# A change to a kernel

A Trainium2 kernel in Tile for eight cores. Each change is traced through the code before it is run; then its result is given, and at the end why.

## The inputs

From the reference program:

~~~python
D_MODEL = 1024
BATCH = 1
SEQ = 512
DEPTH = 2
CHUNK = 64
EPS = 1e-6
ATT_HEAD_DIM = 64
ATT_Q_HEADS = 8
ATT_KV_HEADS = 2
ATT_GROUP = ATT_Q_HEADS // ATT_KV_HEADS
WINDOW = 128
SGU_BLOCK = 128
SGU_GROUPS = 8
SGU_GROUP_DIM = 64
SGU_WIDTH = SGU_GROUPS * SGU_GROUP_DIM
Q_W = ATT_Q_HEADS * ATT_HEAD_DIM
KV_W = ATT_KV_HEADS * ATT_HEAD_DIM
IN_W = Q_W + 2 * KV_W + 2 * SGU_WIDTH
MIX_W = Q_W + SGU_WIDTH
D_FF = 4 * D_MODEL
kernel_name = "hybrid_swa_sink_alibi_gmlp_block"
_drawn_inputs = setup_float32
def setup_float32(seed: int = 0) -> dict:
    key = jax.random.key(0)
    ks = jax.random.split(key, 12)
    f32 = jnp.float32
    x = jax.random.normal(ks[0], (BATCH, SEQ, D_MODEL), f32)
    norm_mix = 1.0 + 0.05 * jax.random.normal(ks[1], (DEPTH, D_MODEL), f32)
    w_in = jax.random.normal(ks[2], (DEPTH, D_MODEL, IN_W), f32) * D_MODEL ** -0.5
    sinks = 0.5 * jax.random.normal(ks[3], (DEPTH, ATT_Q_HEADS), f32)
    w_s = jax.random.normal(ks[4], (DEPTH, SGU_GROUPS, SGU_BLOCK, SGU_BLOCK), f32) * SGU_BLOCK ** -0.5
    b_s = 1.0 + 0.1 * jax.random.normal(ks[5], (DEPTH, SGU_GROUPS, SGU_BLOCK), f32)
    w_o = jax.random.normal(ks[6], (DEPTH, MIX_W, D_MODEL), f32) * MIX_W ** -0.5
    norm_ffn = 1.0 + 0.05 * jax.random.normal(ks[7], (DEPTH, D_MODEL), f32)
    w_up = jax.random.normal(ks[8], (DEPTH, D_MODEL, D_FF), f32) * D_MODEL ** -0.5
    w_down = jax.random.normal(ks[9], (DEPTH, D_FF, D_MODEL), f32) * D_FF ** -0.5
    norm_final = 1.0 + 0.05 * jax.random.normal(ks[10], (D_MODEL,), f32)
    return {"x": x, "norm_mix": norm_mix, "w_in": w_in, "sinks": sinks,
            "w_s": w_s, "b_s": b_s, "w_o": w_o, "norm_ffn": norm_ffn,
            "w_up": w_up, "w_down": w_down, "norm_final": norm_final}
def setup_float32(seed=0):
    import zlib
    import numpy as np
    out = dict(_drawn_inputs(seed))
    spreads = {}
    factors = {'sinks': 6.901}
    for name, (base, spread) in spreads.items():
        noise = np.random.default_rng([zlib.crc32(name.encode()), seed]).standard_normal(out[name].shape)
        drawn = base * np.exp(spread * noise) if base else spread * noise
        out[name] = __import__('jax').numpy.asarray(drawn.astype(out[name].dtype))
    for name, factor in factors.items():
        out[name] = (out[name] * factor).astype(out[name].dtype)
    return out
def setup_inputs():
    return {k: jnp.asarray(v).astype(jnp.bfloat16) for k, v in setup_float32(0).items()}
~~~

## The kernel

This version passes the check below.

~~~python
import numpy as np
import ml_dtypes
import concourse.bass as bass
from concourse import mybir
BF = mybir.dt.bfloat16
F32 = mybir.dt.float32
ALU = mybir.AluOpType
ACTF = mybir.ActivationFunctionType
AX = mybir.AxisListType
C8 = ("core_a", "core_b", "hbm")
NG = 4
F = 72
FS = 65
EPS = 1e-6
GC = 0.7978845608028654
def input_shard_spec():
    return {
        "x": (None, None, C8),
        "norm_mix": (None, C8),
        "norm_ffn": (None, C8),
        "norm_final": (C8,),
        "sinks": (None, C8),
        "w_s": (None, C8, None, None),
        "b_s": (None, C8, None),
        "w_o": (None, None, C8),
        "w_up": (None, None, C8),
        "w_down": (None, C8, None),
    }
def _bias_table():
    q = np.arange(64)[:, None]
    k = np.arange(128)[None, :]
    dist = np.abs(q + 64 - k).astype(np.float32)
    both = np.concatenate([np.concatenate([dist[:, 64:], dist[:, :64]], 1), dist], 0)
    tab = np.zeros((8, 128, 2, 128), np.float32)
    for h in range(8):
        b = -8.0 * (2.0 ** -(h + 1)) * both
        tab[h, :, 0] = b
        first = b.copy()
        first[0:64, 64:128] = -1e31
        tab[h, :, 1] = first
    return tab.reshape(8, 128, 256).astype(ml_dtypes.bfloat16)
class Bank:
    def __init__(self, dt):
        self.dt, self.t, self.idx = dt, None, None
class Op:
    __slots__ = ("fifo", "i", "durs", "fn", "r", "w", "alloc", "free", "g", "bias", "preds", "succs", "prio", "start",
                 "end", "eng", "after", "dma", "inst", "name", "ready")
class Graph:
    def __init__(self):
        self.ops, self.writers = [], {}
    def op(self, name, durs, fn, r=(), w=(), alloc=None, free=(), g=0, after=0.0, dma=0.0, fifo=False):
        o = Op()
        o.fifo = fifo
        durs = DUR.get(name, durs)
        o.i, o.name, o.durs, o.fn, o.r, o.w = len(self.ops), name, durs, fn, list(r), list(w)
        o.alloc, o.free, o.g, o.after, o.dma = alloc, list(free), g, after, dma
        o.inst, o.succs = None, []
        for k in o.w:
            self.writers.setdefault(k, []).append(o)
        self.ops.append(o)
        return o
    def link(self):
        for o in self.ops:
            o.preds = []
            for k in o.r:
                for p in self.writers[k]:
                    if p is not o:
                        o.preds.append(p)
                        p.succs.append(o)
    def schedule(self, stagger, weights):
        for o in reversed(self.ops):
            d = min(o.durs.values()) + (o.dma + 0.9 if o.dma else 0.15)
            o.prio = d + max((s.prio for s in o.succs), default=0.0)
        for o in self.ops:
            o.bias = o.prio - stagger * o.g + weights.get(o.name, 0.0) if o.name not in FIXED else FIXED[o.name]
        free = {"PE": 0.0, "ACT": 0.0, "DVE": 0.0, "POOL": 0.0, "SP": 0.0}
        dma_free, lanes = 0.0, []
        queue = [o for o in self.ops if o.fifo]
        head = {o.i: n for n, o in enumerate(queue)}
        nq = 0
        banks = [0.0] * 8
        missing = {o.i: len(o.preds) for o in self.ops}
        ready, order = [], []
        def arrive(o):
            o.ready = {}
            for e in o.durs:
                t = o.after
                for p in o.preds:
                    hop = 0.02 if p.dma else (0.06 if p.eng == e else (0.2 if p.eng == "PE" else 0.13))
                    t = max(t, p.end + hop)
                o.ready[e] = t
            ready.append(o)
        for o in self.ops:
            if not o.preds:
                arrive(o)
        while ready:
            best = None
            bank_t = min(banks)
            cand = []
            for o in ready:
                e_best = None
                if o.fifo and head[o.i] != nq:
                    continue
                for e, d in o.durs.items():
                    s = max(free[e], o.ready[e])
                    if o.alloc is not None:
                        s = max(s, bank_t)
                    if o.dma and e != "POOL" and len(lanes) >= 8:
                        s = max(s, lanes[-8])
                    if e_best is None or s + d < e_best[0]:
                        e_best = (s + d, s, e)
                cand.append((e_best[1], e_best[2], o))
            lo = min(c[0] for c in cand)
            best = max((c for c in cand if c[0] <= lo + 1e-9), key=lambda c: c[2].bias)
            s, e, o = best
            ready.remove(o)
            o.start, o.eng = s, e
            o.end = s + o.durs[e]
            free[e] = o.end
            if o.alloc is not None:
                b = max((i for i in range(8) if banks[i] <= s + 1e-9), key=lambda i: banks[i])
                o.alloc.idx = b
                banks[b] = 1e9
            for f in o.free:
                banks[f.idx] = o.end + 0.15
            if o.dma:
                ds = max(o.end + (0.45 if e == "POOL" else 0.65), dma_free)
                dma_free = ds + o.dma
                o.end = dma_free + (0.3 if e == "POOL" else 0.95)
                if e != "POOL":
                    lanes.append(o.end)
                if o.fifo:
                    nq += 1
            order.append(o)
            for q in o.succs:
                missing[q.i] -= 1
                if missing[q.i] == 0:
                    arrive(q)
        assert len(order) == len(self.ops)
        order.sort(key=lambda o: (o.start, o.i))
        return max(o.end for o in self.ops), order
DUR = {
    'add': {'DVE': 0.202},
    'bna': {'DVE': 0.075},
    'bns': {'DVE': 0.135},
    'dg': {'DVE': 0.163},
    'dnev': {'ACT': 0.478, 'DVE': 0.6},
    'evA': {'ACT': 0.304, 'DVE': 0.325},
    'evB': {'DVE': 0.258},
    'exp': {'ACT': 0.387},
    'fcp': {'DVE': 0.131, 'ACT': 0.16},
    'gate': {'DVE': 0.196},
    'gel': {'DVE': 0.202},
    'gin': {'DVE': 0.202},
    'hsq': {'ACT': 0.307, 'DVE': 0.202},
    'mev': {'DVE': 0.131, 'ACT': 0.16},
    'npay': {'DVE': 0.196, 'ACT': 0.293},
    'nsq': {'ACT': 0.2, 'DVE': 0.202},
    'osc': {'ACT': 0.198, 'DVE': 0.192},
    'ptev': {'ACT': 0.158, 'DVE': 0.131},
    'qkev': {'ACT': 0.264, 'DVE': 0.198},
    'rbev': {'ACT': 0.158, 'DVE': 0.198},
    'rl': {'DVE': 0.075},
    'rz': {'DVE': 0.335},
    'smax': {'DVE': 0.263},
    'st': {'DVE': 0.077},
    'tanh': {'ACT': 0.2},
    'usq': {'ACT': 0.251},
    'vn': {'DVE': 0.223},
    'vw': {'ACT': 0.147, 'DVE': 0.085, 'POOL': 0.176},
    'wst': {'DVE': 0.25},
    'x0': {'ACT': 0.158, 'DVE': 0.198},
    'trqk': {'PE': 0.14},
    'sc': {'PE': 0.16},
    'trp': {'PE': 0.07},
    'trm': {'PE': 0.07},
    'pv': {'PE': 0.1},
    'nst': {'PE': 0.04},
    'up': {'PE': 1.07},
    'dn': {'PE': 1.07},
    'inA': {'PE': 0.79},
    'inB': {'PE': 0.54},
    'wo': {'PE': 0.54},
    'sum': {'PE': 0.54},
}
FIXED = {"warm": -1e6, "lda": 1e3, "table": 500.0}
STAGGER = 1.0
WEIGHTS = {}
def kernel(tc, ins, outs):
    build(tc, ins, outs)
def build(tc, ins, outs):
    nc = tc.nc
    out = outs[0]
    G = Graph()
    SYNC = mybir.DependencyInfo(mybir.DependencyClass.Sync, mybir.DependencyReason.DATA)
    ET = mybir.EngineType
    import contextlib
    with contextlib.ExitStack() as es:
        kp = es.enter_context(tc.sbuf_pool(name="keep", bufs=1))
        pp = es.enter_context(tc.psum_pool(name="ps", bufs=1))
        def keep(shape, dt, name):
            return kp.tile(shape, dt, name=name, tag=name)
        def lazy(shape, dt, name, tag=None):
            box = []
            def get():
                if not box:
                    box.append(kp.tile(shape, dt, name=name, tag=tag or name))
                return box[0]
            return get
        def engine(o):
            return {"ACT": nc.scalar, "DVE": nc.vector, "POOL": nc.gpsimd, "PE": nc.tensor, "SP": nc.sync}[o.eng]
        XG = {(l, g): keep([128, 8, F], F32, f"xg{l}{g}") for l in range(3) for g in range(NG)}
        XF = {(l, g): keep([128, 8, F], F32, f"xf{l}{g}") for l in range(2) for g in range(NG)}
        MG = {(l, g): keep([128, 8, 128], BF, f"mg{l}{g}") for l in range(2) for g in range(NG)}
        RV = {(l, g): keep([128, 8, 128], BF, f"rv{l}{g}") for l in range(2) for g in range(NG)}
        W_IN = [keep([128, 8, 320], BF, f"win{l}") for l in range(2)]
        W_O = [keep([128, 8, 128], BF, f"wo{l}") for l in range(2)]
        W_UP = [keep([128, 8, 512], BF, f"wup{l}") for l in range(2)]
        W_DN = [keep([128, 4, 1024], BF, f"wdn{l}") for l in range(2)]
        xin = keep([128, NG, 128], BF, "xin")
        gm = keep([128, 2], BF, "gm")
        gf = keep([128, 2], BF, "gf")
        gl = keep([128, 1], BF, "gl")
        bias = keep([128, 2, 128], BF, "bias")
        sink = keep([128, 2], BF, "sink")
        wsl = keep([128, 2, 128], BF, "wsl")
        bsb = keep([128, 2], BF, "bsb")
        ident = keep([128, 128], BF, "ident")
        ones = keep([128, 128], BF, "ones")
        zeroT = keep([64, 64], BF, "zeroT")
        mhalf = keep([128, 1], F32, "mhalf")
        gm32 = keep([128, 2], F32, "gm32")
        gf32 = keep([128, 2], F32, "gf32")
        gl32 = keep([128, 1], F32, "gl32")
        bs32 = keep([128, 2], F32, "bs32")
        sk32 = keep([128, 2], F32, "sk32")
        WST = keep([128, 2, 128], BF, "wst")
        TSC = {(l, g): keep([128, 129], F32, f"tsc{l}{g}") for l in range(2) for g in range(NG)}
        btab = nc.inline_tensor(_bias_table(), name="alibi_bias")
        cc_box, sems, gates = [], [], []
        def PE(name, dur, fn, **kw):
            return G.op(name, {"PE": dur}, lambda o: fn(), **kw)
        def load(name, dma, dst, src, key, after=0.0, eng="SP"):
            def run(o):
                to, frm = dst, src
                if callable(src):
                    to, frm = src()
                    to = dst if to is None else to
                d = engine(o).dma_start(out=to, in_=frm)
                done = [q for q in gates if q.end <= o.start]
                if after > 0 and done:
                    gate = max(done, key=lambda q: q.end)
                    tc.add_manual_dep(d.ins, gate.inst.ins.name, SYNC, reason="load order")
                return d
            return G.op(name, {eng: {"ldp": 1.41, "ldd": 0.46}.get(name, 0.38)}, run, w=[key], after=after, dma=dma, fifo=eng == "SP")
        def send(name, dst, src_fn, key_in, key_out, g, cols=None, a2a=False):
            def run(o):
                cc, s = cc_box[0], sems.pop()
                if a2a:
                    inc = cc.remote_dma_broadcast_einops(dst[:], src_fn()[:], remote_sem=s, rearrange="R p S f -> S p R f")
                else:
                    d = dst[:] if cols is None else dst[:, :, 0:cols]
                    inc = cc.remote_dma_broadcast_einops(d, src_fn()[:], remote_sem=s, repeat="R p f -> S p R f")
                cc.wait_inc(s, inc, acquire=[dst[:]])
            return G.op(name, {"POOL": 0.06}, run, r=key_in, w=[key_out], g=g, dma=0.74)
        def win_segment(l, i, eng):
            pid = get_pid(eng)
            kvh = pid // 4
            src = ins["w_in"][l].rearrange("(k p) n -> p k n", p=128)
            off = (pid * 64, kvh * 64 + 512, kvh * 64 + 640, pid * 64 + 768, pid * 64 + 1280)[i]
            return W_IN[l][:, :, i * 64:(i + 1) * 64], src[:, :, bass.ds(off, 64)]
        def win_key(l, i):
            return ("winA", l) if i < 3 else ("winB", l)
        load("ld", 0.74, xin[:], ins["x"][0].rearrange("(n p) d -> p n d", p=128), "xin")
        pids = {}
        def get_pid(eng):
            if eng not in pids:
                pids[eng] = (nc.scalar if eng == "ACT" else nc.sync).partition_id()
            return pids[eng]
        load("lda", 0.11, gm[:], ins["norm_mix"].rearrange("l d -> d l"), "gm", eng="ACT")
        load("lda", 0.06, sink[:], ins["sinks"].rearrange("l o -> o l").to_broadcast([128, 2]), "sink", eng="ACT")
        G.op("table", {"ACT": 1.28}, lambda o: None, after=0.01)
        for i in range(5):
            load("ldp" if i == 0 else "ldd", 0.73, None, lambda i=i: win_segment(0, i, "SP"), win_key(0, i))
        load("ldd", 0.18, bias[:].rearrange("p a b -> p (a b)"),
             lambda: (None, btab[bass.ds(get_pid("SP"), 1)].rearrange("a p f -> p (a f)")), "bias")
        for name, dma, dst, src in (("wsl", 0.37, wsl, ins["w_s"].rearrange("l o i j -> i (l o) j")),
                                    ("bsb", 0.11, bsb, ins["b_s"].rearrange("l o i -> i (l o)")),
                                    ("gf", 0.11, gf, ins["norm_ffn"].rearrange("l d -> d l"))):
            load("ld", dma, dst[:], src, name, 4.5)
        def load_wo(l, after):
            for half in range(2):
                load("ld", 0.74, W_O[l][half * 64:(half + 1) * 64],
                     ins["w_o"][l][half * 512:(half + 1) * 512, :].rearrange("(k p) n -> p k n", p=64), ("wo", l),
                     after + half * 1.4 if after else 0.0)
        def load_wup(l, after, step=1.4):
            src = ins["w_up"][l].rearrange("(k p) n -> p k n", p=128)
            for i in range(4):
                load("ld", 0.77, W_UP[l][:, i * 2:i * 2 + 2], src[:, i * 2:i * 2 + 2], ("wup", l), after + step * i)
        def load_wdn(l, after, step=1.4):
            src = ins["w_down"][l].rearrange("(k p) n -> p k n", p=128)
            for i in range(4):
                load("ld", 0.77, W_DN[l][:, i], src[:, i], ("wdn", l), after + step * i)
        load_wo(0, 7.0)
        load_wup(0, 9.0, 1.0)
        load_wdn(0, 13.0, 1.2)
        load("ld", 0.06, gl[:], ins["norm_final"].rearrange("(d o) -> d o", o=1), "gl", 17.5)
        t = 18.0
        for i in range(5):
            load("ldp" if i == 0 else "ldd", 0.73, None, lambda i=i: win_segment(1, i, "SP"), win_key(1, i), t)
            t += 1.4
        load_wo(1, t)
        load_wup(1, t + 3)
        load_wdn(1, t + 9)
        def c_ident(o):
            nc.gpsimd.memset(ident[:], 0.0)
            return nc.gpsimd.affine_select(out=ident[:], in_=ident[:], compare_op=ALU.not_equal, fill=1.0, base=0,
                                           pattern=[[-1, 128]], channel_multiplier=1)
        G.op("c", {"POOL": 0.6}, c_ident, w=["ident"])
        def c_const(o):
            nc.vector.memset(ones[:], 1.0)
            nc.vector.memset(zeroT[:], 0.0)
            nc.vector.memset(mhalf[:], -0.5)
            for l in range(2):
                nc.vector.memset(WST[64:128, l, 0:64], 0.0)
        G.op("c", {"DVE": 0.6}, c_const, w=["ones", "zeroT", "mhalf", "wst_z"])
        wb = Bank(F32)
        def warm():
            for i in range(4):
                j = nc.tensor.matmul(wb.t[:, 0:128], lhsT=ones[:], rhs=ones[:], start=True, stop=True)
            return j
        for i in range(14):
            PE("warm", 0.43, warm, r=["ones"], w=["warm"], alloc=wb if i == 0 else None, free=[wb] if i == 13 else [])
        def castop(dst, src, kin, kout, after=0.0):
            G.op("cast", {"DVE": 0.07}, lambda o: nc.vector.tensor_copy(dst, src), r=[kin], w=[kout], after=after)
        castop(gm32[:], gm[:], "gm", "gm32")
        castop(gf32[:], gf[:], "gf", "gf32", 12.0)
        castop(gl32[:], gl[:], "gl", "gl32", 26.0)
        G.op("cast", {"DVE": 0.07}, lambda o: nc.vector.tensor_scalar(
            out=bs32[:], in0=bsb[:], scalar1=0.5, scalar2=None, op0=ALU.mult), r=["bsb"], w=["bs32"], after=11.5)
        def c_sink(o):
            nc.vector.tensor_scalar(out=sk32[:], in0=sink[:], scalar1=-1.0, scalar2=None, op0=ALU.mult)
            for l in range(2):
                for g in range(NG):
                    nc.vector.tensor_copy(TSC[l, g][:, 128:129], sk32[:, l:l + 1])
        G.op("c", {"DVE": 0.8}, c_sink, r=["sink"], w=["sk32"])
        for l in range(2):
            b = Bank(BF)
            PE("tr", 0.1, lambda b=b, l=l: nc.tensor.transpose(b.t[:, 0:128], wsl[:, l, :], ident[:]),
               r=["wsl", "ident"], w=[("wsp", l)], alloc=b, after=10.8)
            def wsc(o, b=b, l=l):
                nc.vector.tensor_scalar(out=WST[0:64, l, :], in0=b.t[0:64, 0:128], scalar1=0.5, scalar2=None, op0=ALU.mult)
                return nc.vector.tensor_scalar(out=WST[64:128, l, 64:128], in0=b.t[64:128, 64:128], scalar1=0.5,
                                               scalar2=None, op0=ALU.mult)
            G.op("wst", {"DVE": 0.3}, wsc, r=[("wsp", l), "wst_z"], w=[("wst", l)], free=[b])
        X = {}
        def pow_op(name, src, src_key, out_key, tag, g):
            r = lazy([128, 1], F32, tag)
            G.op(name, {"POOL": 0.51}, lambda o: nc.gpsimd.tensor_tensor(out=r()[:], in0=src()[:], in1=mhalf[:], op=ALU.pow),
                 r=[src_key, "mhalf"], w=[out_key], g=g)
            return r
        def mean_sq(tag, buf, key, g):
            st = lazy([128, 1], F32, tag)
            G.op("st", {"DVE": 0.08}, lambda o: nc.vector.tensor_reduce(
                out=st()[:], in_=buf[:, :, 64:65].rearrange("p r o -> p (r o)"), axis=AX.X, op=ALU.add),
                r=[key], w=[("st", tag)], g=g)
            return st
        def norm_send(x, xkey, gain, gkey, dst, okey, g, tag, final=False):
            sq = lazy([128, 128], BF, f"sq{tag}", f"sq{g}")
            pay = lazy([128, FS], F32, f"pay{tag}")
            b = Bank(F32)
            G.op("nsq", {"ACT": 0.21}, lambda o: nc.scalar.activation(sq()[:], x()[:], ACTF.Square)
                 if o.eng == "ACT" else nc.vector.tensor_tensor(out=sq()[:], in0=x()[:], in1=x()[:], op=ALU.mult),
                 r=[xkey], w=[("sq", tag)], g=g)
            PE("nst", 0.06, lambda: nc.tensor.matmul(b.t[:, 0:1], lhsT=sq()[:], rhs=ones[:, 0:1], start=True, stop=True),
               r=[("sq", tag), "ones"], w=[("sps", tag)], alloc=b, g=g)
            G.op("nstat", {"DVE": 0.07}, lambda o: nc.vector.tensor_scalar(
                out=pay()[:, 64:65], in0=b.t[:, 0:1], scalar1=1.0 / 1024, scalar2=EPS / 8, op0=ALU.mult, op1=ALU.add),
                r=[("sps", tag)], w=[("pay", tag)], free=[b], g=g)
            def scaled(o, dst_ap):
                if o.eng == "DVE":
                    return nc.vector.tensor_scalar(out=dst_ap, in0=x()[:], scalar1=gain, scalar2=None, op0=ALU.mult)
                return nc.scalar.activation(dst_ap, x()[:], ACTF.Copy, scale=gain)
            if not final:
                G.op("npay", {"DVE": 0.2, "ACT": 0.3}, lambda o: scaled(o, pay()[:, 0:64].bitcast(BF)),
                     r=[xkey, gkey], w=[("pay", tag)], g=g)
            else:
                xb = lazy([128, 128], BF, f"xb{tag}")
                b2 = Bank(BF)
                G.op("npay", {"DVE": 0.2, "ACT": 0.3}, lambda o: scaled(o, xb()[:]), r=[xkey, gkey], w=[("xb", tag)], g=g)
                PE("tr", 0.09, lambda: nc.tensor.transpose(b2.t[:, 0:128], xb()[:], ident[:]),
                   r=[("xb", tag)], w=[("xbt", tag)], alloc=b2, g=g)
                G.op("fcp", {"DVE": 0.14, "ACT": 0.2}, lambda o: copy(o, pay()[:, 0:64].bitcast(BF), b2.t[:, 0:128]),
                     r=[("xbt", tag)], w=[("pay", tag)], free=[b2], g=g)
            send("sx", dst, pay, [("pay", tag)], okey, g, cols=FS)
        def copy(o, dst, src):
            if o.eng == "ACT":
                return nc.scalar.copy(dst, src)
            return (nc.gpsimd if o.eng == "POOL" else nc.vector).tensor_copy(dst, src)
        for g in range(NG):
            b2 = Bank(BF)
            PE("tr", 0.09, lambda b2=b2, g=g: nc.tensor.transpose(b2.t[:, 0:128], xin[:, g, :], ident[:]),
               r=["xin", "ident"], w=[("x0p", g)], alloc=b2, g=g)
            x0 = lazy([128, 128], F32, f"x0_{g}")
            G.op("x0", {"DVE": 0.16, "ACT": 0.2}, lambda o, b2=b2, x0=x0: copy(o, x0()[:], b2.t[:, 0:128]),
                 r=[("x0p", g)], w=[("x", 0, g)], free=[b2], g=g)
            X[g] = (x0, ("x", 0, g))
            norm_send(x0, ("x", 0, g), gm32[:, 0:1], "gm32", XG[0, g], ("xg", 0, g), g, f"i{g}")
        QKV, QKT = {}, {}
        def s0(l, g):
            T = f"{l}{g}"
            st = mean_sq(f"stg{T}", XG[l, g], ("xg", l, g), g)
            r = pow_op("pow", st, ("st", f"stg{T}"), ("r", l, g), f"r{T}", g)
            xk = lambda k: XG[l, g][:, k, 0:64].bitcast(BF)
            ba, bb = Bank(F32), Bank(F32)
            def proj(b, c0, n):
                for k in range(8):
                    i = nc.tensor.matmul(b.t[:, 0:n], lhsT=xk(k), rhs=W_IN[l][:, k, c0:c0 + n], start=(k == 0), stop=(k == 7))
                return i
            PE("inA", 0.78, lambda: proj(ba, 0, 192), r=[("xg", l, g), ("winA", l)], w=[("qkvp", l, g)], alloc=ba, g=g)
            PE("inB", 0.52, lambda: proj(bb, 192, 128), r=[("xg", l, g), ("winB", l)], w=[("uvp", l, g)], alloc=bb, g=g)
            qkv = lazy([128, 192], BF, f"qkv{T}")
            QKV[l, g] = qkv
            def ev(o):
                if o.eng == "ACT":
                    return nc.scalar.activation(qkv()[:], ba.t[:, 0:192], ACTF.Copy, scale=r()[:])
                return nc.vector.tensor_scalar(out=qkv()[:], in0=ba.t[:, 0:192], scalar1=r()[:], scalar2=None, op0=ALU.mult)
            G.op("evA", {"ACT": 0.33, "DVE": 0.28}, ev, r=[("qkvp", l, g), ("r", l, g)], w=[("qkv", l, g)], free=[ba], g=g)
            uv = lazy([128, 128], F32, f"uv{T}", f"uv{g}")
            usq = lazy([128, 128], F32, f"usq{T}", f"usq{g}")
            G.op("evB", {"DVE": 0.2}, lambda o: nc.vector.tensor_scalar(
                out=uv()[:], in0=bb.t[:, 0:128], scalar1=r()[:], scalar2=None, op0=ALU.mult),
                r=[("uvp", l, g), ("r", l, g)], w=[("uv", l, g)], g=g)
            G.op("usq", {"ACT": 0.3}, lambda o: nc.scalar.activation(usq()[:], bb.t[:, 0:128], ACTF.Square, scale=r()[:]),
                 r=[("uv", l, g)], w=[("usq", l, g)], free=[bb], g=g)
            bt = Bank(BF)
            def tqk():
                nc.tensor.transpose(bt.t[0:64, 0:128], qkv()[:, 0:64], ident[:])
                return nc.tensor.transpose(bt.t[0:64, 128:256], qkv()[:, 64:128], ident[:])
            PE("trqk", 0.16, tqk, r=[("qkv", l, g), "ident"], w=[("qkp", l, g)], alloc=bt, g=g)
            qk = lazy([64, 256], BF, f"qk{T}")
            QKT[l, g] = qk
            G.op("qkev", {"DVE": 0.26, "ACT": 0.3}, lambda o: copy(o, qk()[:], bt.t[0:64, 0:256]),
                 r=[("qkp", l, g)], w=[("qk", l, g)], free=[bt], g=g)
            bsx = Bank(F32)
            def scores():
                prev = zeroT[:] if g == 0 else QKT[l, g - 1]()[:, 192:256]
                nc.tensor.matmul(bsx.t[0:64, 0:64], lhsT=qk()[:, 0:64], rhs=qk()[:, 128:192], start=True, stop=True)
                nc.tensor.matmul(bsx.t[0:64, 64:128], lhsT=qk()[:, 0:64], rhs=prev, start=True, stop=True)
                return nc.tensor.matmul(bsx.t[64:128, 0:128], lhsT=qk()[:, 64:128], rhs=qk()[:, 128:256], start=True, stop=True)
            PE("sc", 0.15, scores, r=[("qk", l, g), "zeroT"] + ([("qk", l, g - 1)] if g else []), w=[("scp", l, g)], alloc=bsx, g=g)
            t_ = TSC[l, g]
            nm = lazy([128, 1], F32, f"nm{T}")
            G.op("smax", {"DVE": 0.21}, lambda o: nc.vector.tensor_tensor_reduce(
                out=t_[:, 0:128], in0=bsx.t[:, 0:128], in1=bias[:, 1 if g == 0 else 0, :], scale=-0.125,
                scalar=sk32[:, l:l + 1], op0=ALU.add, op1=ALU.min, accum_out=nm()[:]),
                r=[("scp", l, g), "bias", "sk32"], w=[("t", l, g)], free=[bsx], g=g)
            p = lazy([128, 129], BF, f"p{T}", f"p{g}")
            ls = lazy([128, 1], F32, f"ls{T}")
            rl = lazy([128, 1], F32, f"rl{T}")
            G.op("exp", {"ACT": 0.38}, lambda o: nc.scalar.activation(
                p()[:], t_[:], ACTF.Exp, bias=nm()[:], scale=-1.0, accum_out=ls()[:]),
                r=[("t", l, g)], w=[("p", l, g)], g=g)
            G.op("rl", {"DVE": 0.07}, lambda o: nc.vector.reciprocal(rl()[:], ls()[:]), r=[("p", l, g)], w=[("rl", l, g)], g=g)
            bp = Bank(BF)
            PE("trp", 0.09, lambda: nc.tensor.transpose(bp.t[:, 0:128], p()[:, 0:128], ident[:]),
               r=[("p", l, g)], w=[("ptp", l, g)], alloc=bp, g=g)
            pT = lazy([128, 128], BF, f"pT{T}", f"pT{g}")
            G.op("ptev", {"DVE": 0.15, "ACT": 0.2}, lambda o: copy(o, pT()[:], bp.t[:, 0:128]),
                 r=[("ptp", l, g)], w=[("pT", l, g)], free=[bp], g=g)
            bo = Bank(F32)
            vkeys = []
            if g:
                vw = lazy([128, 64], BF, f"vw{T}", f"vw{g}")
                for lo, src, k in ((0, qkv, ("qkv", l, g)), (64, QKV[l, g - 1], ("qkv", l, g - 1))):
                    G.op("vw", {"POOL": 0.18, "DVE": 0.11, "ACT": 0.16}, lambda o, lo=lo, src=src: copy(
                        o, vw()[lo:lo + 64, :], src()[lo:lo + 64, 128:192]), r=[k], w=[("vw", l, g)], g=g)
                vkeys = [("vw", l, g)]
            def pv():
                n, v0 = (128, vw()[:]) if g else (64, qkv()[0:64, 128:192])
                nc.tensor.matmul(bo.t[0:64, 0:64], lhsT=pT()[0:n, 0:64], rhs=v0, start=True, stop=True)
                return nc.tensor.matmul(bo.t[64:128, 0:64], lhsT=pT()[:, 64:128], rhs=qkv()[:, 128:192], start=True, stop=True)
            PE("pv", 0.12, pv, r=[("pT", l, g)] + vkeys, w=[("op", l, g)], alloc=bo, g=g)
            mx = lazy([128, 128], BF, f"mx{T}", f"mx{g}")
            def sc_o(o):
                if o.eng == "DVE":
                    return nc.vector.tensor_scalar(out=mx()[:, 0:64], in0=bo.t[:, 0:64], scalar1=rl()[:], scalar2=None, op0=ALU.mult)
                return nc.scalar.activation(mx()[:, 0:64], bo.t[:, 0:64], ACTF.Copy, scale=rl()[:])
            G.op("osc", {"DVE": 0.14, "ACT": 0.25}, sc_o, r=[("op", l, g), ("rl", l, g)], w=[("mx", l, g)], free=[bo], g=g)
            G.op("gin", {"DVE": 0.2}, lambda o: nc.vector.scalar_tensor_tensor(
                out=usq()[:], in0=usq()[:], scalar=1.0 / 0.044715, in1=uv()[:], op0=ALU.add, op1=ALU.mult),
                r=[("usq", l, g)], w=[("gin", l, g)], g=g)
            th = lazy([128, 128], F32, f"th{T}", f"th{g}")
            G.op("tanh", {"ACT": 0.2}, lambda o: nc.scalar.activation(th()[:], usq()[:], ACTF.Tanh, scale=GC * 0.044715),
                 r=[("gin", l, g)], w=[("th", l, g)], g=g)
            g2 = lazy([128, 128], F32, f"g2{T}", f"g2{g}")
            G.op("gel", {"DVE": 0.2}, lambda o: nc.vector.scalar_tensor_tensor(
                out=g2()[:], in0=th()[:], scalar=1.0, in1=uv()[:], op0=ALU.add, op1=ALU.mult),
                r=[("th", l, g)], w=[("g2", l, g)], g=g)
            bst = lazy([128, 6], F32, f"bst{T}")
            mv = lazy([128, 2], F32, f"mv{T}")
            ve = lazy([128, 1], F32, f"ve{T}")
            G.op("bns", {"DVE": 0.14}, lambda o: nc.vector.bn_stats(bst()[:], g2()[:, 64:128]), r=[("g2", l, g)], w=[("bst", l, g)], g=g)
            G.op("bna", {"DVE": 0.08}, lambda o: nc.vector.bn_aggr(mv()[:], bst()[:]), r=[("bst", l, g)], w=[("mv", l, g)], g=g)
            G.op("ve", {"DVE": 0.07}, lambda o: nc.vector.tensor_scalar(
                out=ve()[:], in0=mv()[:, 1:2], scalar1=4 * EPS, scalar2=None, op0=ALU.add), r=[("mv", l, g)], w=[("ve", l, g)], g=g)
            rs = pow_op("pow", ve, ("ve", l, g), ("rs", l, g), f"rs{T}", g)
            vn = lazy([128, 64], BF, f"vn{T}", f"vn{g}")
            G.op("vn", {"DVE": 0.14}, lambda o: nc.vector.tensor_scalar(
                out=vn()[:], in0=g2()[:, 64:128], scalar1=mv()[:, 0:1], scalar2=rs()[:], op0=ALU.subtract, op1=ALU.mult),
                r=[("rs", l, g)], w=[("vn", l, g)], g=g)
            bg = Bank(F32)
            PE("gmm", 0.05, lambda: nc.tensor.matmul(bg.t[:, 0:64], lhsT=WST[:, l, :], rhs=vn()[:], start=True, stop=True),
               r=[("vn", l, g), ("wst", l)], w=[("gp", l, g)], alloc=bg, g=g)
            G.op("gate", {"DVE": 0.14}, lambda o: nc.vector.scalar_tensor_tensor(
                out=mx()[:, 64:128], in0=bg.t[:, 0:64], scalar=bs32[:, l:l + 1], in1=g2()[:, 0:64], op0=ALU.add, op1=ALU.mult),
                r=[("gp", l, g), "bs32"], w=[("mx", l, g)], free=[bg], g=g)
            bm = Bank(BF)
            PE("trm", 0.09, lambda: nc.tensor.transpose(bm.t[:, 0:128], mx()[:], ident[:]),
               r=[("mx", l, g)], w=[("mp", l, g)], alloc=bm, g=g)
            mpay = lazy([128, 128], BF, f"mpay{T}")
            G.op("mev", {"DVE": 0.15, "ACT": 0.2}, lambda o: copy(o, mpay()[:], bm.t[:, 0:128]),
                 r=[("mp", l, g)], w=[("mpay", l, g)], free=[bm], g=g)
            send("sm", MG[l, g], mpay, [("mpay", l, g)], ("mg", l, g), g)
        def s1(l, g):
            b = Bank(F32)
            def mm():
                for k in range(8):
                    i = nc.tensor.matmul(b.t[:, 0:128], lhsT=W_O[l][:, k, :], rhs=MG[l, g][:, k, :], start=(k == 0), stop=(k == 7))
                return i
            PE("wo", 0.52, mm, r=[("mg", l, g), ("wo", l)], w=[("wop", l, g)], alloc=b, g=g)
            x, xkey = X[g]
            x1 = lazy([128, 128], F32, f"x1_{l}{g}")
            k1 = ("x1", l, g)
            G.op("add", {"DVE": 0.2}, lambda o: nc.vector.tensor_tensor(out=x1()[:], in0=b.t[:, 0:128], in1=x()[:], op=ALU.add),
                 r=[("wop", l, g), xkey], w=[k1], free=[b], g=g)
            X[g] = (x1, k1)
            norm_send(x1, k1, gf32[:, l:l + 1], "gf32", XF[l, g], ("xf", l, g), g, f"f{l}{g}")
        def s2(l, g):
            T = f"{l}{g}"
            xf = XF[l, g]
            st = mean_sq(f"stf{T}", xf, ("xf", l, g), g)
            r = pow_op("pow", st, ("st", f"stf{T}"), ("rf", l, g), f"rf{T}", g)
            dg = lazy([128, 128], BF, f"dg{T}", f"dg{g}")
            G.op("dg", {"DVE": 0.14}, lambda o: nc.vector.tensor_scalar(
                out=dg()[:], in0=ident[:], scalar1=r()[:], scalar2=None, op0=ALU.mult), r=[("rf", l, g)], w=[("dg", l, g)], g=g)
            br = Bank(F32)
            PE("rb", 0.07, lambda: nc.tensor.matmul(br.t[:, 0:128], lhsT=ones[:], rhs=dg()[:], start=True, stop=True),
               r=[("dg", l, g), "ones"], w=[("rbp", l, g)], alloc=br, g=g)
            rb = lazy([128, 128], F32, f"rb{T}", f"rb{g}")
            G.op("rbev", {"ACT": 0.2, "DVE": 0.2}, lambda o: copy(o, rb()[:], br.t[:, 0:128]),
                 r=[("rbp", l, g)], w=[("rb", l, g)], free=[br], g=g)
            h = lazy([128, 4, 128], BF, f"h{T}", f"h{g}")
            for pr in range(2):
                b = Bank(F32)
                def up(pr=pr, b=b):
                    for f in range(2):
                        for k in range(8):
                            c = (pr * 2 + f) * 128
                            i = nc.tensor.matmul(b.t[:, f * 128:(f + 1) * 128], lhsT=W_UP[l][:, k, c:c + 128],
                                                 rhs=xf[:, k, 0:64].bitcast(BF), start=(k == 0), stop=(k == 7))
                    return i
                PE("up", 1.04, up, r=[("xf", l, g), ("wup", l)], w=[("upp", l, g, pr)], alloc=b, g=g)
                rz = lazy([128, 2, 128], BF, f"rz{T}{pr}", f"rz{g}{pr}")
                G.op("rz", {"DVE": 0.34}, lambda o, b=b, rz=rz: nc.vector.scalar_tensor_tensor(
                    out=rz()[:], in0=b.t[:, 0:256].rearrange("p (f t) -> p f t", f=2), scalar=0.0,
                    in1=rb()[:].unsqueeze(1).to_broadcast([128, 2, 128]), op0=ALU.max, op1=ALU.mult),
                    r=[("upp", l, g, pr), ("rb", l, g)], w=[("rz", l, g, pr)], free=[b], g=g)
                def sqr(o, pr=pr, rz=rz):
                    if o.eng == "ACT":
                        return nc.scalar.activation(h()[:, pr * 2:pr * 2 + 2, :], rz()[:], ACTF.Square)
                    return nc.vector.tensor_tensor(out=h()[:, pr * 2:pr * 2 + 2, :], in0=rz()[:], in1=rz()[:], op=ALU.mult)
                G.op("hsq", {"ACT": 0.31, "DVE": 0.21}, sqr, r=[("rz", l, g, pr)], w=[("h", l, g)], g=g)
            snd = lazy([128, 8, 128], BF, f"snd{T}", f"snd{g}")
            for half in range(2):
                b = Bank(F32)
                def down(half=half, b=b):
                    for d in range(4):
                        for f in range(4):
                            c = (half * 4 + d) * 128
                            i = nc.tensor.matmul(b.t[:, d * 128:(d + 1) * 128], lhsT=W_DN[l][:, f, c:c + 128],
                                                 rhs=h()[:, f, :], start=(f == 0), stop=(f == 3))
                    return i
                PE("dn", 1.04, down, r=[("h", l, g), ("wdn", l)], w=[("dnp", l, g, half)], alloc=b, g=g)
                G.op("dnev", {"ACT": 0.55, "DVE": 0.6}, lambda o, half=half, b=b: copy(
                    o, snd()[:, half * 4:half * 4 + 4, :].rearrange("p a b -> p (a b)"), b.t[:]),
                    r=[("dnp", l, g, half)], w=[("snd", l, g)], free=[b], g=g)
            send("sr", RV[l, g], snd, [("snd", l, g)], ("rv", l, g), g, a2a=True)
        def s3(l, g):
            b = Bank(F32)
            def mm():
                for k in range(8):
                    i = nc.tensor.matmul(b.t[:, 0:128], lhsT=ident[:], rhs=RV[l, g][:, k, :], start=(k == 0), stop=(k == 7))
                return i
            PE("sum", 0.52, mm, r=[("rv", l, g)], w=[("sump", l, g)], alloc=b, g=g)
            x, xkey = X[g]
            x2 = lazy([128, 128], F32, f"x2_{l}{g}")
            k2 = ("x2", l, g)
            G.op("add", {"DVE": 0.2}, lambda o: nc.vector.tensor_tensor(out=x2()[:], in0=b.t[:, 0:128], in1=x()[:], op=ALU.add),
                 r=[("sump", l, g), xkey], w=[k2], free=[b], g=g)
            X[g] = (x2, k2)
            if l == 0:
                norm_send(x2, k2, gm32[:, 1:2], "gm32", XG[1, g], ("xg", 1, g), g, f"g{l}{g}")
            else:
                norm_send(x2, k2, gl32[:, 0:1], "gl32", XG[2, g], ("xg", 2, g), g, f"g{l}{g}", final=True)
        def s4(g):
            xg = XG[2, g]
            st = mean_sq(f"sto{g}", xg, ("xg", 2, g), g)
            r = pow_op("pow", st, ("st", f"sto{g}"), ("ro", g), f"ro{g}", g)
            ob = lazy([128, 8, 128], BF, f"o{g}", f"snd{g}")
            for h0, h1, durs in ((0, 6, {"DVE": 0.4}), (6, 8, {"ACT": 0.34})):
                def fin(o, h0=h0, h1=h1):
                    src = xg[:, h0:h1, 0:64].bitcast(BF)
                    if o.eng == "ACT":
                        return nc.scalar.activation(ob()[:, h0:h1, :], src, ACTF.Copy, scale=r()[:])
                    return nc.vector.tensor_scalar(out=ob()[:, h0:h1, :], in0=src, scalar1=r()[:], scalar2=None, op0=ALU.mult)
                G.op("fin", durs, fin, r=[("ro", g)], w=[("o", g)], g=g)
            G.op("st_out", {"SP": 0.38}, lambda o: nc.sync.dma_start(
                out=out[0, g * 128:(g + 1) * 128, :], in_=ob()[:].rearrange("p a b -> p (a b)")),
                r=[("o", g)], w=[("out", g)], g=g, dma=0.74)
        for l in range(2):
            for s in (s0, s1, s2, s3):
                for g in range(NG):
                    s(l, g)
        for g in range(NG):
            s4(g)
        G.link()
        span, order = G.schedule(STAGGER, WEIGHTS)
        print("model makespan", span)
        es.enter_context(tc.manual_schedule(engines={ET.PE, ET.Activation, ET.DVE, ET.Pool, ET.SP}))
        cc = es.enter_context(tc.collective(replica_groups=[list(range(8))], sems=36,
                                            shared_outs=[t[:] for d in (XG, XF, MG, RV) for t in d.values()]))
        cc_box.append(cc)
        sems.extend(cc.sems)
        for o in order:
            if o.alloc is not None:
                a = o.alloc
                a.t = pp.tile([128, 512] if a.dt == F32 else [128, 1024], a.dt, name=f"ps{a.idx}", tag=f"ps{a.idx}")
            _n0 = nc.next_id() if False else None
            o.inst = o.fn(o)
            print("OP", o.name, o.eng, o.g, round(o.start,3), round(o.end,3), getattr(getattr(o.inst,'ins',None),'name',None), o.durs[o.eng])
            if o.eng in ("PE", "ACT", "DVE") and not o.dma and o.inst is not None:
                gates.append(o)
~~~

## The check

Each version is built for the chip and then run in the instruction-level simulator with its race detector on. The run must end, and the outputs must be finite and agree with the reference within bounds. A version can fail by a data race, a semaphore race, a deadlock, NaN or inf, wrong values, a read of memory that it has not written, or a refusal by the build. The simulator fills memory that was never written with NaN and refuses most reads of bytes that still belong to an earlier tile. Tile gives a tile its slot at its first write; tiles of one tag take their slots in the order in which the code first writes them, while other ready work may be reordered; a deadlock over slots is found when the kernel is built. The race detector takes semaphore waits and drains, with what follows from them, as order. Queue order serves between TensorE's matmuls and transposes, except in the row-tile case below; on another engine it does not order a compute instruction's write after an earlier compute instruction's read, whatever the distance. It also counts as data races, when nothing orders them, two engines on one PSUM bank and 32-partition quadrant, reads included; two matmuls from different row tiles of one tiling mode into one bank and quadrant; and two Pool instructions in which different Q7 cores both read or both write the same 16 partitions, the cores being counted from each operand's start partition. A wait on an engine's compute instruction covers its earlier compute instructions. Most reads of SBUF or PSUM bytes last written under another tensor's name are refused, padding included.

## Change 1, to the kernel above

~~~diff
--- before.py
+++ after.py
@@ -43,14 +43,14 @@
     def __init__(self, dt):
         self.dt, self.t, self.idx = dt, None, None
 class Op:
-    __slots__ = ("fifo", "i", "durs", "fn", "r", "w", "alloc", "free", "g", "bias", "preds", "succs", "prio", "start",
+    __slots__ = ("fifo", "sk", "dur", "i", "durs", "fn", "r", "w", "alloc", "free", "g", "bias", "preds", "succs", "prio", "start",
                  "end", "eng", "after", "dma", "inst", "name", "ready")
 class Graph:
     def __init__(self):
-        self.ops, self.writers = [], {}
+        self.ops, self.writers, self.stage = [], {}, "init"
     def op(self, name, durs, fn, r=(), w=(), alloc=None, free=(), g=0, after=0.0, dma=0.0, fifo=False):
         o = Op()
-        o.fifo = fifo
+        o.fifo, o.sk = fifo, self.stage
         durs = DUR.get(name, durs)
         o.i, o.name, o.durs, o.fn, o.r, o.w = len(self.ops), name, durs, fn, list(r), list(w)
         o.alloc, o.free, o.g, o.after, o.dma = alloc, list(free), g, after, dma
@@ -67,18 +67,35 @@
                     if p is not o:
                         o.preds.append(p)
                         p.succs.append(o)
-    def schedule(self, stagger, weights):
+    def priorities(self):
         for o in reversed(self.ops):
             d = min(o.durs.values()) + (o.dma + 0.9 if o.dma else 0.15)
             o.prio = d + max((s.prio for s in o.succs), default=0.0)
+    def schedule(self, plan):
+        stages, kinds, loads = plan
         for o in self.ops:
-            o.bias = o.prio - stagger * o.g + weights.get(o.name, 0.0) if o.name not in FIXED else FIXED[o.name]
-        free = {"PE": 0.0, "ACT": 0.0, "DVE": 0.0, "POOL": 0.0, "SP": 0.0}
+            o.bias = FIXED[o.name] if o.name in FIXED else o.prio + stages.get(o.sk, 0.0) + kinds.get(o.name, 0.0)
+        ticks, fills, dense = {}, [], sum(o.name in ("up", "dn") for o in self.ops)
+        for i, t in loads.items():
+            self.ops[i].after = t
+        def pe_clock(t):
+            n = int((t + PHASE) / TICK)
+            if ticks.get(n - 1, 0.0) < 3060:
+                return 1.625
+            return 1.0 if ticks.get(n - 2, 0.0) >= 3060 else 0.8125
+        def pe_count(t, dur, cols):
+            end = t + dur
+            while t < end - 1e-9:
+                n = int((t + PHASE) / TICK + 1e-9)
+                e = min(end, (n + 1) * TICK - PHASE)
+                ticks[n] = ticks.get(n, 0.0) + cols * (e - t) / dur
+                t = e
+        free = {"PE": 0.9, "ACT": 0.0, "DVE": 0.0, "POOL": 0.0, "SP": 0.0}
         dma_free, lanes = 0.0, []
         queue = [o for o in self.ops if o.fifo]
         head = {o.i: n for n, o in enumerate(queue)}
         nq = 0
-        banks = [0.0] * 8
+        banks = [0.0] * 7
         missing = {o.i: len(o.preds) for o in self.ops}
         ready, order = [], []
         def arrive(o):
@@ -113,12 +130,29 @@
             lo = min(c[0] for c in cand)
             best = max((c for c in cand if c[0] <= lo + 1e-9), key=lambda c: c[2].bias)
             s, e, o = best
+            assert s < 1e6, "no free bank"
             ready.remove(o)
             o.start, o.eng = s, e
-            o.end = s + o.durs[e]
+            o.dur = o.durs[e]
+            if e == "PE":
+                gap = s - free["PE"]
+                if gap > 0.4 and dense:
+                    f, stop = free["PE"], s - 0.15 - 0.15 * gap
+                    n, t = 0, f
+                    while t < stop:
+                        d = 256 / 1950 * pe_clock(t)
+                        pe_count(t, d, 256)
+                        n, t = n + 1, t + d
+                    fills.append((f, n))
+                if o.name in ("up", "dn"):
+                    dense -= 1
+                cols = 1950 * o.dur
+                o.dur *= pe_clock(s)
+                pe_count(s, o.dur, cols)
+            o.end = s + o.dur
             free[e] = o.end
             if o.alloc is not None:
-                b = max((i for i in range(8) if banks[i] <= s + 1e-9), key=lambda i: banks[i])
+                b = max((i for i in range(7) if banks[i] <= s + 1e-9), key=lambda i: banks[i])
                 o.alloc.idx = b
                 banks[b] = 1e9
             for f in o.free:
@@ -137,6 +171,7 @@
                 if missing[q.i] == 0:
                     arrive(q)
         assert len(order) == len(self.ops)
+        self.fills = fills
         order.sort(key=lambda o: (o.start, o.i))
         return max(o.end for o in self.ops), order
 DUR = {
@@ -183,9 +218,133 @@
     'wo': {'PE': 0.54},
     'sum': {'PE': 0.54},
 }
-FIXED = {"warm": -1e6, "lda": 1e3, "table": 500.0}
-STAGGER = 1.0
-WEIGHTS = {}
+PHASE, TICK = 8.72, 3.4133
+FIXED = {"c0": 1e3, "lda": 1e3, "table": 500.0}
+PLAN = ({'00s0': 10.5,
+  '00s1': -2.2,
+  '00s2': 9.6,
+  '00s3': 3.9,
+  '01s0': -0.2,
+  '01s1': 13.2,
+  '01s2': -0.5,
+  '01s3': 0.4,
+  '02s0': -0.2,
+  '02s1': 2.8,
+  '02s2': 4.4,
+  '02s3': -9.4,
+  '03s0': -2.0,
+  '03s1': 22.5,
+  '03s2': -6.0,
+  '03s3': -10.7,
+  '10s0': 8.9,
+  '10s1': 10.3,
+  '10s2': -2.7,
+  '10s3': -1.3,
+  '11s0': -0.8,
+  '11s1': 6.7,
+  '11s2': -2.9,
+  '11s3': 6.9,
+  '12s0': -7.1,
+  '12s1': 0.4,
+  '12s2': -0.4,
+  '12s3': -9.3,
+  '13s0': -6.6,
+  '13s1': 0.2,
+  '13s2': -2.9,
+  '13s3': -6.9,
+  'init': 6.6,
+  'o0': 0.6,
+  'o1': -14.3,
+  'o2': 0.4,
+  'o3': -12.2},
+ {'add': -6.3,
+  'bna': 7.3,
+  'bns': -0.8,
+  'c': -2.4,
+  'cast': 2.7,
+  'dg': -0.4,
+  'dn': 1.4,
+  'dnev': -2.3,
+  'evA': -0.8,
+  'evB': -10.3,
+  'exp': 1.1,
+  'fcp': -2.1,
+  'fin': -1.1,
+  'gate': 6.0,
+  'gel': 4.5,
+  'gin': 10.4,
+  'gmm': -6.1,
+  'hsq': 14.4,
+  'inA': -3.4,
+  'inB': 5.5,
+  'lda': 6.8,
+  'ldd': 1.6,
+  'ldp': 2.8,
+  'mev': 5.1,
+  'npay': 1.0,
+  'nsq': 0.4,
+  'nst': 3.9,
+  'nstat': 3.1,
+  'osc': -6.4,
+  'pow': -1.6,
+  'ptev': 6.8,
+  'pv': 16.3,
+  'qkev': 1.6,
+  'rb': 8.8,
+  'rbev': 4.9,
+  'rl': -1.0,
+  'rz': 6.2,
+  'sc': 10.3,
+  'sm': -1.7,
+  'smax': -3.1,
+  'sr': -7.9,
+  'st': -9.7,
+  'st_out': 2.3,
+  'sum': 0.4,
+  'sx': 7.6,
+  'table': -11.3,
+  'tanh': 7.6,
+  'tr': 12.3,
+  'trm': 3.0,
+  'trp': 1.3,
+  'trqk': 8.4,
+  'up': 0.3,
+  'usq': 5.6,
+  've': 6.9,
+  'vn': 1.9,
+  'vw': -7.0,
+  'wo': -0.9,
+  'wst': 0.6,
+  'x0': 5.0},
+ {10: 4.4,
+  11: 5.1,
+  12: 2.7,
+  13: 2.0,
+  14: 1.7,
+  15: 2.5,
+  16: 2.5,
+  17: 2.8,
+  18: 5.0,
+  19: 4.3,
+  20: 12.4,
+  21: 11.9,
+  22: 16.5,
+  23: 17.1,
+  24: 21.4,
+  25: 11.3,
+  26: 14.2,
+  27: 23.3,
+  28: 19.7,
+  29: 23.7,
+  30: 20.6,
+  31: 24.2,
+  32: 21.8,
+  33: 22.7,
+  34: 14.6,
+  35: 15.2,
+  36: 29.0,
+  37: 30.1,
+  38: 30.3})
 def kernel(tc, ins, outs):
     build(tc, ins, outs)
 def build(tc, ins, outs):
@@ -227,6 +386,7 @@
         bsb = keep([128, 2], BF, "bsb")
         ident = keep([128, 128], BF, "ident")
         ones = keep([128, 128], BF, "ones")
+        wide = keep([128, 256], BF, "wide")
         zeroT = keep([64, 64], BF, "zeroT")
         mhalf = keep([128, 1], F32, "mhalf")
         gm32 = keep([128, 2], F32, "gm32")
@@ -319,18 +479,12 @@
         G.op("c", {"POOL": 0.6}, c_ident, w=["ident"])
         def c_const(o):
             nc.vector.memset(ones[:], 1.0)
+            nc.vector.memset(wide[:], 1.0)
             nc.vector.memset(zeroT[:], 0.0)
             nc.vector.memset(mhalf[:], -0.5)
             for l in range(2):
                 nc.vector.memset(WST[64:128, l, 0:64], 0.0)
-        G.op("c", {"DVE": 0.6}, c_const, w=["ones", "zeroT", "mhalf", "wst_z"])
-        wb = Bank(F32)
-        def warm():
-            for i in range(4):
-                j = nc.tensor.matmul(wb.t[:, 0:128], lhsT=ones[:], rhs=ones[:], start=True, stop=True)
-            return j
-        for i in range(14):
-            PE("warm", 0.43, warm, r=["ones"], w=["warm"], alloc=wb if i == 0 else None, free=[wb] if i == 13 else [])
+        G.op("c0", {"DVE": 0.7}, c_const, w=["ones", "zeroT", "mhalf", "wst_z"])
         def castop(dst, src, kin, kout, after=0.0):
             G.op("cast", {"DVE": 0.07}, lambda o: nc.vector.tensor_copy(dst, src), r=[kin], w=[kout], after=after)
         castop(gm32[:], gm[:], "gm", "gm32")
@@ -621,23 +775,29 @@
         for l in range(2):
             for s in (s0, s1, s2, s3):
                 for g in range(NG):
+                    G.stage = f"{l}{g}{s.__name__}"
                     s(l, g)
         for g in range(NG):
+            G.stage = f"o{g}"
             s4(g)
         G.link()
-        span, order = G.schedule(STAGGER, WEIGHTS)
+        G.priorities()
+        span, order = G.schedule(PLAN)
         print("model makespan", span)
         es.enter_context(tc.manual_schedule(engines={ET.PE, ET.Activation, ET.DVE, ET.Pool, ET.SP}))
         cc = es.enter_context(tc.collective(replica_groups=[list(range(8))], sems=36,
                                             shared_outs=[t[:] for d in (XG, XF, MG, RV) for t in d.values()]))
         cc_box.append(cc)
         sems.extend(cc.sems)
+        fills = list(G.fills)
+        filler = pp.tile([128, 512], F32, name="filler", tag="filler")
         for o in order:
+            while fills and (fills[0][0], 0) <= (o.start, o.eng == "PE"):
+                for _ in range(fills.pop(0)[1]):
+                    nc.tensor.matmul(filler[:, 0:256], lhsT=ones[:], rhs=wide[:], start=True, stop=True)
             if o.alloc is not None:
                 a = o.alloc
                 a.t = pp.tile([128, 512] if a.dt == F32 else [128, 1024], a.dt, name=f"ps{a.idx}", tag=f"ps{a.idx}")
-            _n0 = nc.next_id() if False else None
             o.inst = o.fn(o)
-            print("OP", o.name, o.eng, o.g, round(o.start,3), round(o.end,3), getattr(getattr(o.inst,'ins',None),'name',None), o.durs[o.eng])
             if o.eng in ("PE", "ACT", "DVE") and not o.dma and o.inst is not None:
                 gates.append(o)
~~~

### Trace

1. The diff, hunk by hunk.
 - `Op.__slots__` gains `sk`, `dur`; `Graph.stage` labels ops.
 - `schedule` is split: `priorities()` sets `o.prio`, `schedule(plan)` sets `o.bias` from stage and kind offsets and overwrites `self.ops[i].after` for ids 10..38.
 - `pe_clock`, `pe_count`, `fills`: model of the PE clock and a list of (time, count) filler bursts. `free["PE"]` starts at 0.9.
 - Banks in the model go from 8 to 7; an assert on no free bank is added.
 - `FIXED` drops `warm`, gains `c0`; `PLAN` is added.
 - SBUF tile `wide` [128,256] BF, memset in `c_const`, whose op is renamed `c0`; the warm ops and `wb` go.
 - Emission: PSUM tile `filler` [128,512] F32, filler matmuls between ops; the debug print goes.

2. Attributes. `o.dur = o.durs[e]` and `o.sk = self.stage` need slots, and both names are in the new tuple. `self.stage` is set in `__init__` before any op. `self.fills` is on `Graph`, which has no slots. `o.eng` and `o.start` are set for every op before emission. This closes.

3. Load ids. Counting creations: 0 is xin; 1, 2 are gm and sink; 3 is `table`; 4..8 `win` of layer 0; 9 bias; 10, 11, 12 wsl, bsb, gf; 13, 14 `wo`; 15..18 `wup`; 19..22 `wdn`; 23 gl; 24..28 `win` of layer 1; 29, 30 `wo`; 31..34 `wup`; 35..38 `wdn`. The plan's keys 10..38 therefore hit only SP loads, and the removed warm ops came later in the numbering. The times are not monotonic (24 at 21.4, 25 at 11.3). Does that stall the queue? `if o.fifo and head[o.i] != nq: continue` admits only the head, a load has no preds, so the head is always in `ready`; load 25 just starts after load 24. The closure's own `after` keeps its old value and is tested only with `> 0`.

4. The gate of a load. `done = [q for q in gates if q.end <= o.start]`: such a q started earlier, so it has been emitted. Every manual edge points backwards in one total order, so no cycle arises from it. Ops returning None, such as `c_const`, are excluded by `o.inst is not None`. No gate refers to a removed warm op.

5. Does a new order break data flow? `order.sort(key=lambda o: (o.start, o.i))`; a successor's start is at least `p.end + hop`, with hop at least 0.02, and p has positive duration. So each declared reader is emitted after all its writers, whatever the offsets in `PLAN`. Undeclared reads must be reached transitively: `trp`, `trm` and `sum` read `ident`, behind `trqk` which names it; `pv` reads `qkv` behind `pT`; `sc_o` names `rl`; `vn` reads `mv` and `g2` behind `rs`; `exp` reads column 128 of `TSC` behind `smax`, which names `sk32`. `usq` reads `bb` and `r`, behind `uv`. All are ordered by keys.

6. Shared tags with one slot. Could layer 1's tile be first written before layer 0's last reader is emitted? `sq{g}`: `nst` precedes `sx`, hence all later work of g. `uv`, `usq`, `th`, `g2` are last read by `gel`, `tanh`, `gate` and kin, all ahead of `trm`, `sm`, `s1`. `p{g}` is read by `trp`, then `pT`, `pv`, `osc`, `mx`. `vw{g}` ends at `pv`. `dg`, `rb`, `rz`, `h` end before `dn` finishes, hence before `sr`. `snd{g}` is read by `sr`, and layer 1's `dnev` and then `ob` lie behind `rv` of that g. Neighbouring groups share only `qkv{T}` and `qk{T}`, whose tags are unique. Except for `vw{g}`, whose second copy names only the `qkv` of group g - 1, no slot cycle can follow from reordering.

7. PSUM count. Model indices are `range(7)`, so tags ps0..ps6, one 2 KiB bank each, plus `filler`, 512×4 = 2048 bytes: 8 banks, exactly the 8 per partition. An alloc op takes b only if `banks[i] <= s`, and b was set to `o.end + 0.15` by the freeing op, so the last reader is emitted before the next tile of that tag is written. Last use of `bb` is `usq`, which carries the free; `evB` comes before it.

8. Could `assert s < 1e6` fire? It needs every remaining candidate to wait on a bank. Banks are freed by evictions that need no bank, with one exception: `rz` needs `rb`, whose PE op allocates. `up` could hold 7 banks with `rb` pending only if over three groups of `up` ran before the `st`, `pow`, `dg` chain of about 1 us delivered any `rb`. Kind offsets 8.8 for `rb` against 0.3 for `up` also favour `rb`. Groups differ in stage offset by stage, yet an available `rb` is in the same stage key as its `up`. Very unlikely, though the full schedule cannot be run by hand.

9. Filler operands. The first burst has f = 0.9. `c0` has no preds, starts at 0 on DVE with bias 1e3, and `sink` has not landed for the other DVE `c`. Sorted at start 0, its memsets of `ones` and `wide` are emitted before any op with start at or above 0.9 triggers `fills`. So both are written, and Tile orders the matmul behind them. Shapes: lhsT [128,128] BF, rhs [128,256] BF, out 256 fp32 = 1 KiB in one bank; legal.

10. Filler placement and races. `(fills[0][0], 0) <= (o.start, o.eng == "PE")` emits the burst after the PE op that ended at f and before the next one; PE starts grow, so the list is sorted. No other engine touches `filler`, all writers span the full array in one row tile, and the Trainium skill's PSUM page says matmuls start and complete in program order. Each has `start=True`, and no open accumulation group lies in that bank. Values of 128 are finite and never read.

11. Loop ends. `pe_count` moves t to the tick boundary, and the `+ 1e-9` lifts n past it, so it advances. The `while t < stop` loop adds at least 0.1 each trip. A count of zero emits nothing.

12. Sends. 4+8+8+8+8 = 36 pops for `sems=36`. Each XG, XF, MG, RV tile is received once, so no remote write meets an older read. The order is the same on all cores, since nothing in it depends on the core. The lowering of `wait_inc` is not printed.

13. SBUF: `wide` adds 512 bytes. The large buffers sum to 125952 bytes (XG 27648, XF 18432, MG and RV 32768, weights 47104); the rest comes to roughly 72 KB, well below about 208 KiB.

14. Weighing. No fault found. The riskiest new access is the filler matmul reading `wide`, which no key covers; `FIXED`'s `"c0": 1e3` with start 0 and the emission order close it. The residual doubt is the seven-bank assert and unseen builder behaviour. The forecast is a pass.

Verdict before the run: it passes the check (chance of passing: 89 in 100).

### Result

The version passed the check.

## Why change 1 passed

A near version read memory that it had not written, or went out of bounds:

~~~text
concourse.bass_interp.WorkerFailure: Worker process crashed during simulation: 1 (exit code 1), 2 (exit code 1), 3 (exit code 1), 4 (exit code 1), 5 (exit code 1), 6 (exit code 1), 7 (exit code 1)
Worker 1 raised RuntimeError: Attempt to read data for sbuf tensor ones_153 (id: 59) accessed memory that's uninitialized
(The other workers' errors are in this exception's `raised`, and on stderr.)
~~~

From that version to this one:

~~~diff
--- before.py
+++ after.py
@@ -91,5 +91,5 @@
                 ticks[n] = ticks.get(n, 0.0) + cols * (e - t) / dur
                 t = e
-        free = {"PE": 0.0, "ACT": 0.0, "DVE": 0.0, "POOL": 0.0, "SP": 0.0}
+        free = {"PE": 0.9, "ACT": 0.0, "DVE": 0.0, "POOL": 0.0, "SP": 0.0}
         dma_free, lanes = 0.0, []
         queue = [o for o in self.ops if o.fifo]
@@ -220,5 +220,5 @@
 }
 PHASE, TICK = 8.72, 3.4133
-FIXED = {"lda": 1e3, "table": 500.0}
+FIXED = {"c0": 1e3, "lda": 1e3, "table": 500.0}
 PLAN = ({'00s0': 10.5,
   '00s1': -2.2,
@@ -485,5 +485,5 @@
             for l in range(2):
                 nc.vector.memset(WST[64:128, l, 0:64], 0.0)
-        G.op("c", {"DVE": 0.6}, c_const, w=["ones", "zeroT", "mhalf", "wst_z"])
+        G.op("c0", {"DVE": 0.7}, c_const, w=["ones", "zeroT", "mhalf", "wst_z"])
         def castop(dst, src, kin, kout, after=0.0):
             G.op("cast", {"DVE": 0.07}, lambda o: nc.vector.tensor_copy(dst, src), r=[kin], w=[kout], after=after)
@@ -799,7 +799,5 @@
                 a = o.alloc
                 a.t = pp.tile([128, 512] if a.dt == F32 else [128, 1024], a.dt, name=f"ps{a.idx}", tag=f"ps{a.idx}")
-            _n0 = nc.next_id() if False else None
             o.inst = o.fn(o)
-            print("OP", o.name, o.eng, o.g, round(o.start,3), round(o.end,3), getattr(getattr(o.inst,'ins',None),'name',None), o.durs[o.eng])
             if o.eng in ("PE", "ACT", "DVE") and not o.dma and o.inst is not None:
                 gates.append(o)
~~~

The place most easily broken is the filler matmul: `nc.tensor.matmul(filler[:, 0:256], lhsT=ones[:], rhs=wide[:], ...)` is no `Op`, so no key links it to `c_const`, and only emission order does. The guard is `while fills and (fills[0][0], 0) <= (o.start, o.eng == "PE")` together with the first burst's time, which is the initial `free["PE"]`.

In the near version that was 0.0. `(0.0, 0) <= (0.0, False)` holds for the first op of the sorted order, `xin`'s load, so the burst was emitted ahead of the memsets. That fits the message, a read of uninitialized `ones_153`, which is the stationary operand.

With `"PE": 0.9`, ops starting before 0.9 come first. `c0` has no predecessors and is the only DVE op ready at 0, so it starts there and writes both `ones` and `wide`; Tile then orders the matmul after the memsets. The rule comes from the code and the message: a reader emitted before its writer gets no dependency on it. `"c0": 1e3` changes no start, because no other DVE op is ready at 0. The new name and 0.7 fit the model but do not order the read.

The banks fit as well: seven `ps` tags plus `filler` make 8, the count the Trainium skill's PSUM page gives.

On a chip. No chip run of this version is shown, and a pass in the simulator leaves that open.

The trace in hindsight. Step 9 decided it: the first burst at 0.9, `c0` at 0, both memsets emitted first; the near run confirms that this order matters.

Step 14 is false in its credit: "`FIXED`'s `"c0": 1e3` with start 0 and the emission order close it". The bias decides nothing, since `c0` is the only DVE op without predecessors; the initial 0.9 in `free["PE"]` closes it, and 0.0 breaks the same emission order.

The recounts hold: ids 10 to 38, 36 sends, 8 banks, 125952 bytes.

Step 8's assert was left open and the build settles it. Step 12 rested on unprinted `wait_inc` lowering; the call only declares that the semaphore will gain a count, and this core's later reads and writes of the `acquire` buffers wait for it. Step 13's "roughly 72 KB" was an estimate; the build found space.

To carry over. When a change emits instructions outside a kernel's own dependency graph, find the earliest point at which the emission loop can release them and check that every operand's writer is emitted before it, including at time zero and on ties.
